# A change to a kernel

A Trainium2 kernel in raw Bass. Each change is traced through the code before it is run; then its result is given, and at the end why.

## The inputs

From the reference program:

~~~python
D_MODEL = 2048
BATCH = 1
SEQ = 256
DEPTH = 2
HEAD_DIM = 128
EPS = 1e-6
DN_QK_HEADS = 8
DN_V_HEADS = 16
DN_DK = 128
DN_DV = 128
DN_CONV = 4
DN_CHUNK = 64
SW_HEADS = 8
SW_PATTERNS = ((128, 1), (512, 4), (2048, 16))
SW_GROUPS = 3
SW_BLOCK = 128
ROPE_THETA = 500000.0
ROPE_DIM = HEAD_DIM // 4
SC_WIDTH = 3072
SC_CONV = 3
A_Q = DN_QK_HEADS * DN_DK
A_K = DN_QK_HEADS * DN_DK
A_V = DN_V_HEADS * DN_DV
A_Z = A_V
B_Q = SW_GROUPS * SW_HEADS * HEAD_DIM
B_K = SW_HEADS * HEAD_DIM
B_V = SW_HEADS * HEAD_DIM
B_Z = B_V
HYB_IN = A_Q + A_K + A_V + A_Z + 2 * DN_V_HEADS + B_Q + B_K + B_V + B_Z
HYB_MIX = A_V + B_V
N_EVEN = (DEPTH + 1) // 2
N_ODD = DEPTH // 2
DEPTH_2 = 1
SSM_WIDTH = D_MODEL // 2
SSM_GROUP = 16
SSM_GROUPS = SSM_WIDTH // SSM_GROUP
SSM_STATE = 64
DT_MIN = 0.001
DT_MAX = 0.1
ATTN_HEADS = 8
ATTN_WIDTH = ATTN_HEADS * HEAD_DIM
MOBA_BLOCK = 256
MOBA_TOPK = 3
Q_BLOCK = 128
REL_BUCKETS = 32
REL_MAX_DIST = 128
D_FF = 4 * D_MODEL
N_MOD = 6
NEG_INF = -1e30
def setup_inputs(seed=0):
    out = dict(first_inputs(seed))
    for name, value in second_inputs(seed + 1).items():
        if name != "x":
            out[name + "_2"] = value
    return out
def setup_inputs(seed=0):
    import zlib
    import numpy as np
    out = dict(_drawn_inputs(seed))
    spreads = {}
    factors = {'rel_bias_2': 3.609,
     'norm_mix_g_2': 8.0,
     'ssm_a_re_2': 64.0,
     'ssm_a_im_2': 64.0,
     'ssm_log_dt_2': 64.0,
     'ssm_b_re_2': 64.0,
     'ssm_b_im_2': 64.0,
     'ssm_c_re_2': 64.0,
     'ssm_c_im_2': 64.0,
     'w_glu_2': 2.712,
     'b_glu_2': 61.92,
     'norm_mlp_g_2': 6.132,
     'norm_final_g_2': 7.811}
    for name, (base, spread) in spreads.items():
        noise = np.random.default_rng([zlib.crc32(name.encode()), seed]).standard_normal(out[name].shape)
        drawn = base * np.exp(spread * noise) if base else spread * noise
        out[name] = __import__('jax').numpy.asarray(drawn.astype(out[name].dtype))
    for name, factor in factors.items():
        out[name] = (out[name] * factor).astype(out[name].dtype)
    return out
~~~

## The kernel

This version passes the check below. Parts that the changes do not touch are left out, as marked.

~~~python
import math
import numpy as np
import concourse.bass as bass
from concourse import mybir
P = 128
T = 256
D = 2048
KC = D // P
EPS = 1e-6
NEG = -1e30
F32 = mybir.dt.float32
F32R = mybir.dt.float32r
# ... lines 13 to 16 left out
V_HEADS = 16
# ... lines 18 to 26 left out
SLAB_N = 4
SLAB = SLAB_K * SLAB_N * P
# ... lines 29 to 34 stand in the diff
N_HYB = QK_HEADS * HYB_GROUPS_PER_HEAD
OUT_A_K, OUT_B_K = 16, 8
# ... lines 37 to 46 left out
CONST_WIDTHS = [
    ("ident", 128), ("upper", 128), ("ones", 128),
# ... lines 49 to 55 stand in the diff
    at, out = 0, {}
    for name, w in widths:
# ... lines 58 to 68 left out
def program(nc, stack, ins, out_d):
    base0 = 16512
    top = [base0]
    named = [0]
    def place(name, shape, dt=F32):
        n = 4
        for s in shape[1:]:
            n *= s
        n = (n + 31) // 32 * 32
        t = nc.alloc_sbuf_tensor_at(name, list(shape), dt, offset=top[0])
        top[0] += n
        assert top[0] <= 229368, (name, top[0])
        return t
# ... lines 82 to 85 left out
    xs = place("xs", [P, KC, 2 * T], F32R)
# ... lines 87 to 94 left out
    rn = place("rn", [P, 8])
    mhalf = place("mhalf", [P, 8])
    dnh = place("dnh", [P, 8])
    hid_at = top[0]
# ... lines 99 to 115 left out
    ident, upper, ones = C("ident"), C("upper"), C("ones")
    top[0] = arena + 16384
# ... lines 118 to 120 left out
    top[0] = arena
    hyc = place("hyc", [P, HYC_N])
    def H(name):
        at, w = HYC[name]
        return hyc[:, at:at + w]
    cb = place("cb", [P, 4, 4 + T])
    qkv = place("qkv", [P, 4, T])
# ... lines 128 to 132 left out
    gB = place("gB", [P, 4, P])
    eg = place("eg", [P, 2, P])
# ... lines 135 to 141 stand in the diff
    Xm = place("Xm", [P, 4, 64])
    vn0 = place("vn0", [P, 2, P])
# ... lines 144 to 147 left out
    gsel = place("gsel", [P, 4])
    gcum = place("gcum", [P, V_HEADS, 2])
    gnat = place("gnat", [P, V_HEADS, 2])
    ngcum = place("ngcum", [P, V_HEADS, 2])
    beta = place("beta", [P, V_HEADS, 2])
    bhalf = place("bhalf", [P, V_HEADS, 2])
    bexp = place("bexp", [P, V_HEADS, 2])
# ... lines 155 to 161 stand in the diff
    vnat = place("vnat", [P, T])
    bzs = place("bzs", [P, T])
    bth = place("bth", [P, T])
    yb = place("yb", [P, T])
# ... lines 166 to 174 stand in the diff
    uu = place("uu", [P, 4, T])
    pc = place("pc", [P, 4, 2 + T])
    yv = place("yv", [P, 4, T])
    sth = place("sth", [P, 4, T])
    sc_end = top[0]
    top[0] = x_at - 4 * (4 * SLAB + 512)
    ada_at = top[0]
# ... lines 182 to 184 left out
    top[0] = arena2
# ... lines 186 to 203 left out
    top[0] = hid_at
# ... lines 205 to 211 left out
    top[0] = hid_at + 24 * 2 * T * 4
# ... lines 213 to 225 left out
    top[0] = second
# ... lines 227 to 229 left out
    top[0] = hid_at + 24 * 2 * T * 4
# ... lines 231 to 240 left out
    top[0] = toep_at
    ATT_BUFS = ((qvs, mSb, mPT, mvn, my, msm), (place("qvs1", [P, 2, T]), place("mSb1", [P, 384]),
                place("mPT1", [P, 384]), place("mvn1", [P, T]), place("my1", [P, T]), place("msm1", [P, 8])))
    top[0] = second
# ... lines 245 to 249 left out
    def sem(name):
        return stack.enter_context(nc.semaphore(name))
    G = [stack.enter_context(nc.psum_tensor(f"gemm{n}", [P, 512], F32)) for n in range(4)]
    ps0, ps1, ps2, ps3 = [stack.enter_context(nc.psum_tensor(f"side{n}", [P, 512], F32)) for n in range(4)]
# ... lines 254 to 265 left out
    norm_sq, norm_sum, norm_var, norm_rn, norm_bc = (sem("norm_" + n) for n in ("sq", "sum", "var", "rn", "bc"))
    norm_y, norm_hi, xs_ready = sem("norm_y"), sem("norm_hi"), sem("xs_ready")
    dve_step, act_step, pool_step = sem("dve_step"), sem("act_step"), sem("pool_step")
    setup = sem("setup")
    Z = {}
    def S(name):
        if name not in Z:
            Z[name] = sem(name)
        return Z[name]
    def wait_lo(eng, q, slot):
        wait(eng, lo_ready[slot], q + 1)
    def walk(q0, nslabs, split, hook=None, slot0=0, pool=POOL_REST, after=None):
        for sl in range(nslabs):
            nxt = sl + AHEAD
            split(q0 + nxt // RING, nxt % RING, pool if after is None or nxt < nslabs else after)
            if hook is not None:
                hook(slot0 + 2 * sl)
                hook(slot0 + 2 * sl + 1)
    Q_OUTA = N_HYB * 2
# ... lines 285 to 301 left out
    G_MRG = G_QKV + 2
    G_WO = G_MRG + 12
# ... lines 304 to 315 stand in the diff
    ADA_2 = {2 * m: m for m in range(8)}
    ADA_3 = {3 * (m // 2) + m % 2: m for m in range(8)}
# ... lines 318 to 326 left out
    def four(ap):
        return ap.unsqueeze(1).to_broadcast([P, 4, ap.shape[1]])
    block = stack.enter_context(nc.Block())
    @block.sync
    def _(sp):
# ... lines 332 to 341 left out
        sp.dma_start(wab_at[:], ins["wab"]).then_inc(loads["hyb"], 16)
# ... lines 343 to 390 left out
    def _(pe):
        mm = nc.tensor.matmul
        def group(g, q0, nslabs, rhs, ready, hook=None, slot0=0):
            for sl in range(nslabs):
# ... lines 395 to 398 left out
                for n in range(SLAB_N):
                    if sl == 0:
                        wait(pe, bank_freed, 4 * g + n - 3)
                    for k in range(SLAB_K):
# ... lines 403 to 406 left out
                        mm(G[n][:, :], wh[:, slot, at:at + P], xk, start=first, stop=False,
                           skip_group_check=True)
                        op = mm(G[n][:, T:2 * T], wl[:, slot, at:at + P], xk[:, 0:T], start=False, stop=last,
                                skip_group_check=True)
# ... lines 411 to 423 left out
        def norm(n):
            wait(pe, norm_sq, SQ_BEFORE[n] + 4)
            for j in range(4):
                for c in range(2):
                    op = mm(ps0[:, c:c + 1], norm_bufs[n][0][:, j, c * P:(c + 1) * P], ones[:, 0:1],
                            start=(j == 0 and c == 0), stop=(j == 3), skip_group_check=True)
# ... lines 430 to 454 stand in the diff
                pe.wait_ge(S("d_sq"), it + 1)
                for a in range(2):
                    for c in range(2):
                        op = mm(ps0[:, 2 * a + c:2 * a + c + 1], sqq[:, a, c * P:(c + 1) * P], ones[:, 0:1],
                                start=True, stop=True)
                op.then_inc(S("p_norm"), 1)
# ... lines 461 to 477 stand in the diff
                pe.wait_ge(S("a_eg"), it + 1)
                for c in range(2):
                    nc.tensor.transpose(ps0[:, c * P:(c + 1) * P], qkv[:, 1, c * P:(c + 1) * P], ident)
                for j in range(4):
                    op = nc.tensor.transpose(ps1[:, j * P:(j + 1) * P],
                                             qkv[:, 2 + j // 2, (j % 2) * P:(j % 2 + 1) * P], ident)
                op.then_inc(S("p_nat"), 1)
            elif s == 4:
                pe.wait_ge(S("d_A"), it + 1)
                for j in range(4):
                    op = nc.tensor.transpose(ps2[:, j * P:(j + 1) * P], gB[:, j, :], ident)
                op.then_inc(S("p_AT"), 1)
            elif s < 23:
                lv, part = (s - 5) // 3 + 1, (s - 5) % 3
                b = 1 << lv
                if part == 0:
                    wait(pe, S("d_D"), 7 * it + lv)
                    if lv == 1:
                        pe.wait_ge(S("a_nat"), it + 1)
                    for j in range(4):
                        left = Dm[:, j, :].rearrange("p (m two b) -> p m two b", two=2, b=b)[:, :, 0, :]
                        op = mm(ps0[:, j * 64:(j + 1) * 64], AT[:, j, :], left, start=True, stop=True)
                    op.then_inc(S("p_X"), 1)
                elif part == 1:
# ... lines 502 to 504 left out
                    for j in range(4):
                        op = mm(ps0[:, 256 + j * 64:256 + (j + 1) * 64], Em[:, j, :], Xm[:, j, :], start=True, stop=True)
# ... lines 507 to 539 left out
            elif s == 27:
                pe.wait_ge(S("a_o"), it + 1)
                for j in range(4):
                    op = mm(ps2[:, j:j + 1], sqo[:, j, :], ones[:, 0:1], start=True, stop=True)
                op.then_inc(S("p_osum"), 1)
# ... lines 545 to 576 stand in the diff
                pe.wait_ge(S("b_p"), it + 1)
                for j in range(3):
                    op = nc.tensor.transpose(ps3[:, j * P:(j + 1) * P], Pb[:, j * P:(j + 1) * P], ident)
                op.then_inc(S("bp_pt"), 1)
            elif k == 7:
                pe.wait_ge(S("b_pt"), it + 1)
                mm(ps3[:, 0:T], vnat[:, 0:P], PT[:, 0:T], start=True, stop=False, skip_group_check=True)
                mm(ps3[:, P:T], vnat[:, P:T], PT[:, T:T + P], start=False, stop=True,
                   skip_group_check=True).then_inc(S("bp_o"), 1)
        def heads(it):
            def hook(slot):
                if slot in DELTA_AT:
                    delta(DELTA_AT[slot], it)
                if slot in ATTN_AT:
                    attn(ATTN_AT[slot], it)
            return hook
# ... lines 593 to 595 left out
        for gi in range(3):
            group(gi, 2 * gi, 8, xs_of, xs_wait(0), lambda slot: gates(GATE_PE.get(slot)), 16 * gi)
# ... lines 598 to 606 left out
        for gi in range(3):
# ... lines 608 to 635 left out
        def ssm(j):
            def hook(slot):
# ... lines 638 to 664 left out
        mm(ps0[0:8, :], rel_sb[:, :], L("onehot")[0:32, :], start=True, stop=True).then_inc(S("tp_set"), 1)
# ... lines 666 to 668 left out
        for n in range(4):
            if n >= 1:
                pe.wait_ge(S("t_set"), n + 1)
            mm(ps0[:, :], L("flip"), toep[:, 2 * n:2 * n + 2, :], start=True, stop=True).then_inc(S("tp_set"), 1)
# ... lines 673 to 723 left out
    def _(act):
        A = nc.scalar.activation
        steps = [0]
        def link(op):
            steps[0] += 1
            op.then_inc(act_step, 1)
            act.wait_ge(act_step, steps[0])
# ... lines 731 to 733 left out
        def split(q, slot, _):
# ... lines 735 to 737 left out
            A(wh[:, slot, :], raw[:, slot, :], ACT.Copy).then_inc(hi_ready, 1)
        def evac(g, q_end):
            for n in range(SLAB_N):
# ... lines 741 to 745 left out
                A(tmp[:, n, :], G[n][:, T:2 * T], ACT.Copy).then_inc(tmp_ready, 1)
        def norm(n, m=None):
# ... lines 748 to 753 left out
            for q in range(4):
                act.wait_ge(norm_y, 4 * m + q + 1)
                o = xs[:, 4 * q:4 * q + 4, 0:T]
                if shift_of(n) is None:
                    A(o, y[:, :, :], ACT.Copy).then_inc(norm_hi, 1)
# ... lines 759 to 763 left out
        for slot in range(AHEAD):
            split(0, slot, POOL_ALL)
        norm(0, 0)
# ... lines 767 to 783 stand in the diff
            if slot == 26:
                act.wait_ge(S("d_conv"), h + 1)
                A(th[:, :, :], qkv[:, :, :], ACT.Tanh, scale=0.5).then_inc(S("a_tanh"), 1)
            elif slot == 30:
                act.wait_ge(S("d_silu"), h + 1)
                A(sqq[:, 0:2, :], qkv[:, 0:2, :], ACT.Square).then_inc(S("d_sq"), 1)
        def delta(s, it):
# ... lines 791 to 802 left out
            elif s == 3:
                act.wait_ge(S("p_nat"), it + 1)
                for j in range(4):
                    v, c = j // 2, j % 2
                    A(kb[:, j, :], ps0[:, c * P:(c + 1) * P], ACT.Copy, scale=bexp[:, 2 * it + v, c:c + 1])
                    A(rhsv[:, j, :], ps1[:, j * P:(j + 1) * P], ACT.Copy, scale=bhalf[:, 2 * it + v, c:c + 1])
# ... lines 809 to 814 stand in the diff
                A(Em[:, :, :], ps1[:, :], ACT.Copy).then_inc(S("a_E"), 1)
            elif s == 23:
                act.wait_ge(S("p_v0"), it + 1)
                A(vn0[:, :, :], ps2[:, 0:2 * P], ACT.Copy)
                A(wTn[:, :, :], ps2[:, 2 * P:4 * P], ACT.Copy, scale=-1.0).then_inc(S("a_v0"), 1)
            elif s == 26:
                act.wait_ge(S("p_o"), it + 1)
                A(osb[:, :, :], ps1[:, :], ACT.Copy)
                A(sqo[:, :, :], ps1[:, :], ACT.Square).then_inc(S("a_o"), 1)
            elif s == 28:
                act.wait_ge(S("ya"), it + 1)
                A(hid[:, bass.ds(2 * it, 2), 0:T], yh[:, :, :].rearrange("p j i -> p (j i)"), ACT.Copy
                  ).then_inc(S("ya_hi"), 1)
        def attn(k, it):
# ... lines 829 to 838 stand in the diff
                  accum_out=smx[:, 3:4]).then_inc(S("ba_e"), 1)
            elif k == 6:
                act.wait_ge(S("bp_pt"), it + 1)
                A(PT[:, :], ps3[:, 0:384], ACT.Copy).then_inc(S("b_pt"), 1)
            elif k == 7:
                act.wait_ge(S("yb"), it + 1)
                A(hid[:, 16 + it, 0:T], yb[:, :], ACT.Copy).then_inc(S("yb_hi"), 1)
        def heads(it):
            def hook(slot):
                if slot in DELTA_AT:
                    delta(DELTA_AT[slot], it)
                if slot in ATTN_AT:
                    attn(ATTN_AT[slot], it)
# ... lines 852 to 858 stand in the diff
            conv(slot, 0)
        def both(h):
            before = heads(h - 1)
            def hook(slot):
                before(slot)
                conv(slot, h)
            return hook
        hyb(0, first_head)
# ... lines 867 to 873 stand in the diff
                act.dma_start(x[:], ins["x"]).then_inc(loads["xback"], 16)
            evac(G_OUTA + gi, Q_OUTA + 2 * gi + 2)
        with act.Fori(0, 4) as i:
            walk(Q_OUTB + i, 4, split)
# ... lines 878 to 880 left out
        with act.Fori(0, N_SC_ITER) as j:
# ... lines 882 to 887 left out
            A(hid[:, bass.ds(4 * j, 4), 0:T], yv[:, :, :], ACT.Copy).then_inc(S("sc_hi"), 1)
# ... lines 889 to 906 left out
        def ssm(j):
            def hook(slot):
                if slot == 0:
                    A(bs[:, 0, :], bb1[:, bass.ds(j * P, P)], ACT.Copy)
                    A(bs[:, 1, :], bb2[:, bass.ds(j * P, P)], ACT.Copy).then_inc(S("m_bs"), 1)
# ... lines 912 to 918 left out
        with act.Fori(0, SSM_CHUNKS) as j:
# ... lines 920 to 926 left out
            A(hid2[:, 16 + j, 0:T], uT[:, j, :], ACT.Copy).then_inc(S("m_hi"), 1)
        for i in range(2):
# ... lines 929 to 935 left out
            A(hid2[:, 4 * i:4 * i + 4, 0:T], uT[:, 4 * i:4 * i + 4, :], ACT.Copy).then_inc(S("glu_hi"), 1)
# ... lines 937 to 955 left out
        with act.Fori(0, B_HEADS // 2) as pair:
            for s in range(2):
                h, qv = 2 * pair + s, ATT_BUFS[s][0]
                A(qv[:, 0, :], att[:, 3 * h, :], ACT.Copy, scale=DK_SCALE)
                A(qv[:, 1, :], att[:, 3 * h + 2, :], ACT.Copy).then_inc(S("t_qv"), 1)
# ... lines 961 to 968 left out
            for s in range(2):
                h, pt = 2 * pair + s, ATT_BUFS[s][2]
                act.wait_ge(S("tp_pt"), h + 1)
                A(pt[:, :], ATT_BANKS[s][2][:, 0:384], ACT.Copy).then_inc(S("t_pt"), 1)
            for s in range(2):
                h, yh_ = 2 * pair + s, ATT_BUFS[s][4]
                act.wait_ge(S("t_y"), h + 1)
                A(hid2[:, 8 + h, 0:T], yh_[:, :], ACT.Copy).then_inc(S("t_hi"), 1)
        with act.Fori(0, 4) as i:
# ... lines 978 to 989 left out
            A(hid2[:, bass.ds(16 + 4 * i, 4), 0:T], macc[:, :, :], ACT.Copy).then_inc(S("mrg_hi"), 1)
# ... lines 991 to 994 left out
        with act.Fori(0, FF_QUARTERS) as c:
            with act.Fori(0, 4) as i:
# ... lines 997 to 999 left out
                A(hid2[:, bass.ds(4 * i, 4), 0:T], mt[:, :, :], ACT.Copy).then_inc(S("ff_hi"), 1)
# ... lines 1001 to 1004 left out
    def _(pool):
        def split(q, slot, mine):
# ... lines 1007 to 1011 left out
            nc.gpsimd.tensor_tensor(wl[:, slot, :], raw[:, slot, :], wh[:, slot, :].bitcast(F32),
                                    ALU.subtract).then_inc(lo_ready[slot], 1)
        def norm(n):
            pool.wait_ge(norm_var, n + 1)
            nc.gpsimd.tensor_tensor(rn[:, 0:2], nrm[:, 0:2], mhalf[:, 0:2], ALU.pow).then_inc(norm_rn, 1)
        def heads(it):
# ... lines 1018 to 1024 stand in the diff
                elif s == 27:
                    pool.wait_ge(S("d_onrm"), it + 1)
# ... lines 1027 to 1047 stand in the diff
        norm(1)
        with pool.Fori(0, 48) as i:
            walk(Q_SC + i, 4, split)
        with pool.Fori(0, 12) as i:
            walk(Q_SCOUT + i, 4, split)
# ... lines 1053 to 1056 left out
        def tables(j):
            def hook(slot):
# ... lines 1059 to 1088 left out
    def _(dve):
        tt, ts, stt = nc.vector.tensor_tensor, nc.vector.tensor_scalar, nc.vector.scalar_tensor_tensor
        steps = [0]
        def link(op):
            steps[0] += 1
            op.then_inc(dve_step, 1)
            dve.wait_ge(dve_step, steps[0])
# ... lines 1096 to 1098 left out
        def split(q, slot, pools):
# ... lines 1100 to 1104 left out
            tt(wl[:, slot, :], raw[:, slot, :], wh[:, slot, :].bitcast(F32), ALU.subtract).then_inc(lo_ready[slot], 1)
# ... lines 1106 to 1108 left out
        def added(g):
            dve.wait_ge(bank_freed, 4 * g + 4)
# ... lines 1111 to 1117 left out
        def norm(n, m, w, into=None):
# ... lines 1119 to 1126 left out
            ts(nrm[:, 0:2], ps0[:, 0:2], 1.0 / D, EPS, ALU.mult, ALU.add).then_inc(norm_var, 1)
# ... lines 1128 to 1168 left out
        def hc(t):
            return t[:, :, :].rearrange("p h c -> p c h")
# ... lines 1171 to 1202 stand in the diff
            if slot in TAP_AT:
                tap = TAP_AT[slot]
                if tap == 0:
                    added(3 * h)
# ... lines 1207 to 1217 left out
            elif slot == 28:
                dve.wait_ge(S("a_tanh"), h + 1)
                stt(qkv[:, :, :], th[:, :, :], 1.0, qkv[:, :, :], ALU.add, ALU.mult).then_inc(S("d_silu"), 1)
        def delta(s, it):
            if s == 0:
                dve.wait_ge(S("p_norm"), it + 1)
                ts(nrm[:, 0:4], ps0[:, 0:4], 4 * EPS, None, ALU.add).then_inc(S("d_nrm"), 1)
                dve.wait_ge(S("a_z"), it + 1)
                stt(zs[:, :, :], th[:, 2:4, :], 1.0, zz[:, :, :], ALU.add, ALU.mult)
            elif s == 1:
                dve.wait_ge(S("p_bc"), it + 1)
                stt(qkv[:, 0, :], qkv[:, 0, :], DK_SCALE, ps0[:, 0:T], ALU.mult, ALU.mult)
                tt(qkv[:, 1, :], qkv[:, 1, :], ps0[:, T:2 * T], ALU.mult).then_inc(S("d_qk"), 1)
                pv = ps1[:, :].rearrange("p (j i) -> p j i", j=4)
                tt(gA[:, :, :], pv, four(H("mask_t")), ALU.add)
                tt(gB[:, :, :], pv, four(H("mask_s")), ALU.add).then_inc(S("d_gm"), 1)
            elif s == 2:
                dve.wait_ge(S("p_kk"), it + 1)
# ... lines 1236 to 1254 stand in the diff
                b = 1 << lv
                if part == 0:
                    dve.wait_ge(S("p_X"), 6 * it + lv)
                    mask = H("levels")[:, (lv - 1) * 64:lv * 64]
                    tt(Xm[:, :, :], ps0[:, 0:256].rearrange("p (j i) -> p j i", j=4), four(mask), ALU.mult
                       ).then_inc(S("d_X"), 1)
                elif part == 1:
                    dve.wait_ge(S("p_DX"), 6 * it + lv)
                    left = Dm[:, :, :].rearrange("p j (m two b) -> p j m two b", two=2, b=b)[:, :, :, 0, :]
                    pv = ps0[:, 256:512].rearrange("p (j m b) -> p j m b", j=4, b=b)
                    tt(left, pv, left, ALU.add).then_inc(S("d_D"), 1)
# ... lines 1266 to 1273 left out
            elif s == 27:
                dve.wait_ge(S("p_osum"), it + 1)
                ts(nrm[:, 4:8], ps2[:, 0:4], 1.0 / P, EPS, ALU.mult, ALU.add).then_inc(S("d_onrm"), 1)
            elif s == 28:
                dve.wait_ge(S("p_obc"), it + 1)
                yf = yh[:, :, :].rearrange("p j i -> p (j i)")
                link(stt(yf, osb[:, :, :].rearrange("p j i -> p (j i)"), dnh[:, 0:1], ps2[:, :], ALU.mult, ALU.mult))
                tt(yf, yf, zs[:, :, :].rearrange("p v i -> p (v i)"), ALU.mult).then_inc(S("ya"), 1)
                dve.wait_ge(S("ya_hi"), it + 1)
                yv2 = yh[:, :, :].rearrange("p (v c) i -> p v (c i)", v=2)
# ... lines 1284 to 1317 stand in the diff
                dve.wait_ge(S("b_p2"), 2 * it + 1)
                tt(Pb[:, :], Pb[:, :], Sb[:, 2, :], ALU.add).then_inc(S("b_p2"), 1)
# ... lines 1320 to 1322 left out
            elif k == 7:
                dve.wait_ge(S("bp_o"), it + 1)
                stt(yb[:, :], ps3[:, 0:T], 0.5, bzs[:, :], ALU.mult, ALU.mult).then_inc(S("yb"), 1)
# ... lines 1326 to 1328 left out
        def heads(it):
            def hook(slot):
                if slot in DELTA_AT:
                    delta(DELTA_AT[slot], it)
                if slot in ATTN_AT:
                    attn(ATTN_AT[slot], it)
# ... lines 1335 to 1341 stand in the diff
                           (zz[:, n, :] if n < 2 else bb[:, n - 2, :]) if gi == 1 else bb[:, n + 2, :])
                    add(g, n, out)
        def first_head(slot):
            gates(GATE_DVE.get(slot))
            conv(slot, 0)
        def both(h):
            before = heads(h - 1)
            def hook(slot):
                before(slot)
                conv(slot, h)
            return hook
        hyb(0, first_head)
        dve.wait_ge(loads["hyb"], 32)
        with dve.Fori(1, QK_HEADS) as h:
            restart()
# ... lines 1357 to 1363 stand in the diff
                ts(smx[:, 0:1], smx[:, 0:1], 0.0, None, ALU.mult).then_inc(S("first_done"), 1)
# ... lines 1365 to 1367 left out
        with dve.Fori(0, 4) as i:
            restart()
            walk(Q_OUTB + i, 4, split)
# ... lines 1371 to 1385 left out
        def ada(g, m):
            dve.wait_ge(ada_in[m % ADA_RING], 16 * (2 * g + m // ADA_RING + 1))
            for k in range(2):
# ... lines 1389 to 1393 left out
                else:
                    stt(aacc[:, :], src, w, aacc[:, :], ALU.mult, ALU.add).then_inc(S("ada_used"), 1)
                    dve.wait_ge(S("ada_used"), 8 * g + m + 1)
        def beside(g, at, first=0):
            def hook(slot):
# ... lines 1399 to 1401 left out
        def ada_out(g):
            dve.wait_ge(S("ada_sum"), g + 1)
            tt(mod[:, bass.ds(4 * g, 4)], ps2[:, 0:4], V("b_ada", 4 * g, 4), ALU.add).then_inc(S("ada_mod"), 1)
        with dve.Fori(0, N_SC_ITER) as j:
            restart()
            for gi in range(4):
# ... lines 1408 to 1425 left out
                elif gi == 3:
                    dve.wait_ge(S("sca_t"), j + 1)
                    link(stt(cc[:, :, :], sth[:, :, :], 1.0, cc[:, :, :], ALU.add, ALU.mult))
                    stt(yv[:, :, :], yv[:, :, :], 0.5, cc[:, :, :], ALU.mult, ALU.mult).then_inc(S("sc_y"), 1)
# ... lines 1430 to 1435 left out
        R = [trg[:, r, :] for r in range(8)]
# ... lines 1437 to 1473 left out
        with dve.Fori(0, 4) as i:
# ... lines 1475 to 1479 left out
            tt(x[:, bass.ds(4 * i, 4), :], x[:, bass.ds(4 * i, 4), :], uu[:, :, :], ALU.add).then_inc(x_ready, 1)
# ... lines 1481 to 1550 left out
        def ssm(j):
            def hook(slot):
# ... lines 1553 to 1574 left out
        with dve.Fori(0, SSM_CHUNKS) as j:
# ... lines 1576 to 1581 left out
            stt(yt[:, :], uT[:, j, :], V("ssm_d", j, 1), ps2[:, 0:T], ALU.mult, ALU.add).then_inc(S("m_y"), 1)
# ... lines 1583 to 1605 left out
        tt(bvec[:, :], ps0[0:8, :], L("negrow")[0:8, :], ALU.add).then_inc(S("t_set"), 1)
# ... lines 1607 to 1681 left out
        with dve.Fori(0, FF_QUARTERS) as c:
            restart()
            link(nc.vector.memset(macc[:, :, :], 0.0))
            with dve.Fori(0, 4) as i:
# ... lines 1686 to 1690 left out
                stt(mt[:, :, :], fx[:, :, :], 0.0, fx[:, :, :], ALU.max, ALU.mult).then_inc(S("ff"), 1)
# ... lines 1692 to 1700 left out
def _pad_cols(a, n=P):
    out = np.zeros((n, a.shape[1]), np.float32)
    out[:a.shape[0]] = a
    return out
def constant_tables():
# ... lines 1706 to 1714 left out
    nm0 = -((r // 2 == c // 2) & (r == c + 1)).astype(f)
# ... lines 1716 to 1718 left out
    for window, dil in ((128, 1), (512, 4), (2048, 16)):
        rel = q - k
        ok = (rel >= 0) & (rel % dil == 0) & (rel <= window)
        m = np.where(ok, 0.0, NEG).astype(f)
        blocks += [m[0:P, 0:P], m[P:, 0:P], m[P:, P:]]
    half = 16
# ... lines 1725 to 1739 stand in the diff
    nf = np.maximum(n, 1).astype(f)
    large = 16 + (np.log(nf / f(16)) / f(math.log(128 / 16)) * f(16)).astype(np.int32)
    bucket = np.where(n < 16, n, np.minimum(large, 31))
    onehot = ((np.arange(32)[:, None] == bucket[None, :]) & (rel >= 0)[None, :]).astype(f)
    negrow = np.tile(np.where(rel >= 0, 0.0, NEG).astype(f)[None, :], (8, 1))
    top = (i < 64)
# ... lines 1746 to 1754 left out
        out.append(np.ascontiguousarray(np.concatenate([tabs[name] for name, _ in widths], 1), dtype=f))
# ... lines 1756 to 1763 left out
def lay_out(i):
# ... lines 1765 to 1768 left out
    for h in range(QK_HEADS):
        qkv = [h, 8 + h, 16 + 2 * h, 17 + 2 * h]
# ... lines 1771 to 1837 left out
~~~

## The check

Each version is built for the chip and then run in the instruction-level simulator with its race detector on. The run must end, and the outputs must be finite and agree with the reference within bounds. A version can fail by a data race, a semaphore race, a deadlock, NaN or inf, wrong values, a read of memory that it has not written, or a refusal by the build. The simulator fills memory that was never written with NaN and refuses most reads of bytes that still belong to an earlier tile. The race detector takes semaphore waits and drains, with what follows from them, as order. Queue order serves between TensorE's matmuls and transposes, except in the row-tile case below; on another engine it does not order a compute instruction's write after an earlier compute instruction's read, whatever the distance. It also counts as data races, when nothing orders them, two engines on one PSUM bank and 32-partition quadrant, reads included; two matmuls from different row tiles of one tiling mode into one bank and quadrant; and two Pool instructions in which different Q7 cores both read or both write the same 16 partitions, the cores being counted from each operand's start partition. A wait on an engine's compute instruction covers its earlier compute instructions. Most reads of SBUF or PSUM bytes last written under another tensor's name are refused, padding included.

## Change 1, to the kernel above

~~~diff
--- before.py
+++ after.py
@@ -29,6 +29,7 @@
 RING = 4
 AHEAD = 3
 POOL_ALL = (0, 1, 2, 3)
+POOL_NONE = ()
 POOL_REST = (1, 3)
 KSLABS = KC // SLAB_K
 HYB_GROUPS_PER_HEAD = 3
@@ -49,7 +50,7 @@
 ]
 HYB_CONST_WIDTHS = [
     ("mask_t", 128), ("mask_s", 128), ("nm0", 128), ("nm0t", 128), ("levels", 6 * 64),
-    ("att_mask", 3 * 384), ("cos", 256), ("sin", 256), ("rot", 32),
+    ("att_mask", 3 * 384), ("cos", 256), ("sin", 256), ("sel", 32),
 ]
 LATE_CONST_WIDTHS = [("flip", 128), ("onehot", 512), ("negrow", 512), ("emask", 8), ("sgn", 1), ("nsgn", 1)]
 def offsets(widths):
@@ -135,7 +136,6 @@
     kb = place("kb", [P, 4, P])
     kd = place("kd", [P, 2, P])
     rhsv = place("rhsv", [P, 4, P])
-    wab_off = top[0]
     AT = place("AT", [P, 4, P])
     Dm = place("Dm", [P, 4, P])
     Em = place("Em", [P, 4, P])
@@ -155,7 +155,7 @@
     kdecf = place("kdecf", [P, V_HEADS, 2])
     gt = place("gt", [P, 6, 2 * V_HEADS])
     bb = place("bb", [P, 6, T])
-    rb = place("rb", [32, 2, T])
+    rb = nc.alloc_sbuf_tensor_at("rb", [32, 4, T], F32, offset=top[0])
     Sb = place("Sb", [P, PATTERNS, 384])
     Pb = place("Pb", [P, 384])
     PT = place("PT", [P, 384])
@@ -166,9 +166,10 @@
     smx = place("smx", [P, 8])
     osb, sqo = AT, Dm
     yh = kb
-    wab_at = nc.alloc_sbuf_tensor_at("wab", [P, KC, 32], F32, offset=wab_off)
-    wabh = nc.alloc_sbuf_tensor_at("wabh", [P, KC, 32], F32R, offset=wab_off + 2048)
-    wabl = nc.alloc_sbuf_tensor_at("wabl", [P, KC, 32], F32R, offset=wab_off + 4096)
+    gates_at = hid_at + 8 * 2 * T * 4
+    wab2 = nc.alloc_sbuf_tensor_at("wab2", [P, KC, P], F32R, offset=gates_at)
+    wab_at = nc.alloc_sbuf_tensor_at("wab", [P, KC, 32], F32, offset=gates_at + KC * P * 4)
+    gsum = nc.alloc_sbuf_tensor_at("gsum", [64, 2 * T], F32, offset=gates_at + KC * (P + 32) * 4)
     top[0] = arena
     top[0] = arena
     cc = place("cc", [P, 4, T])
@@ -304,12 +305,13 @@
     G_FF = G_WO + 4
     assert Q_END * 4 == ins["stream"].shape[0] - RING
     DELTA_AT = {1 + int(s * 1.55): s for s in range(29)}
-    ATTN_AT = {**{3 + 4 * k: k for k in range(8)}, 25: 8}
+    ATTN_AT = {3: 0, 6: 1, 11: 2, 16: 3, 21: 4, 26: 5, 31: 6, 36: 7}
+    HALVES = [*range(16, 32), *range(0, 16)]
     outa_chunks = list(range(0, 12)) + list(range(16, 20))
     outb_chunks = list(range(12, 16)) + list(range(20, 24))
     TAP_AT = {17: 0, 19: 1, 21: 2, 23: 3}
-    GATE_PE, GATE_ACT = {33: 0, 39: 1}, {18: 0, 35: 1, 37: 2, 41: 3}
-    GATE_DVE = {20: 0, 34: 1, 36: 2, 38: 3, 40: 4, 42: 5}
+    GATE_PE, GATE_ACT = {24: 0, 31: 1, 39: 2}, {12: 0, 35: 1, 37: 2, 41: 3}
+    GATE_DVE = {14: 0, 27: 1, 34: 2, 36: 3, 38: 4, 40: 5, 42: 6}
     TABLE_AT = {s: g for g, s in enumerate((0, 1, 3, 4, 6, 8, 9, 11))}
     SCAN_AT = {s: g for g, s in enumerate((2, 3, 5, 6, 8, 10, 11, 13))}
     SUM_AT = {5: (0,), 6: (1,), 8: (2,), 10: (3,), 11: (4,), 13: (5,), 15: (6, 7)}
@@ -430,25 +432,29 @@
             op.then_inc(norm_sum, 1)
             wait(pe, norm_rn, n + 1)
             for c in range(2):
-                op = mm(ps1[:, c * P:(c + 1) * P], rn[:, c:c + 1].to_broadcast([P, P]), ident, start=True, stop=True)
+                op = nc.tensor.transpose(ps1[:, c * P:(c + 1) * P], rn[:, c:c + 1].to_broadcast([P, P]), ident)
             op.then_inc(norm_bc, 1)
         def gates(step):
             if step == 0:
+                pe.wait_ge(S("l_half"), 2)
                 pe.wait_ge(S("gate_dve"), 1)
-                for c in range(2):
-                    for k in range(KC):
-                        lh = xs[:, k, c * P:(c + 1) * P]
-                        ll = xs[:, k, T + c * P:T + (c + 1) * P]
-                        o = ps0[:, 32 * c:32 * c + 32]
-                        mm(o, lh, wabh[:, k, :], start=(k == 0), stop=False, skip_group_check=True)
-                        mm(o, lh, wabl[:, k, :], start=False, stop=False, skip_group_check=True)
-                        op = mm(o, ll, wabh[:, k, :], start=False, stop=(k == KC - 1), skip_group_check=True)
+                for k in range(KC):
+                    op = mm(ps0[:, :], wab2[:, k, :], xs[:, k, :], start=(k == 0), stop=(k == KC - 1))
                 op.then_inc(S("gate_pe"), 1)
             elif step == 1:
-                pe.wait_ge(S("gate_dve"), 4)
+                pe.wait_ge(S("gate_dve"), 2)
                 for c in range(2):
-                    mm(ps1[:, 16 * c:16 * c + 16], upper, gnat[:, :, c], start=True, stop=True)
-                    op = mm(ps1[:, 32 + 16 * c:48 + 16 * c], ones, gnat[:, :, c], start=True, stop=True)
+                    o = ps1[:, 32 * c:32 * c + 32]
+                    mm(o, gsum[0:64, c * P:(c + 1) * P], H("sel")[0:64, :], start=True, stop=False,
+                       skip_group_check=True)
+                    op = mm(o, gsum[0:32, T + c * P:T + (c + 1) * P], H("sel")[0:32, :], start=False, stop=True,
+                            skip_group_check=True)
+                op.then_inc(S("gate_pe"), 1)
+            elif step == 2:
+                pe.wait_ge(S("gate_dve"), 5)
+                for c in range(2):
+                    mm(ps0[:, 16 * c:16 * c + 16], upper, gnat[:, :, c], start=True, stop=True)
+                    op = mm(ps0[:, 32 + 16 * c:48 + 16 * c], ones, gnat[:, :, c], start=True, stop=True)
                 op.then_inc(S("gate_pe"), 1)
         def delta(s, it):
             if s == 0:
@@ -461,17 +467,15 @@
             elif s == 1:
                 pe.wait_ge(S("l_rn"), it + 1)
                 for j in range(4):
-                    mm(ps0[:, j * P:(j + 1) * P], rn[:, j:j + 1].to_broadcast([P, P]), ident, start=True, stop=True)
+                    nc.tensor.transpose(ps0[:, j * P:(j + 1) * P], rn[:, j:j + 1].to_broadcast([P, P]), ident)
                 for j in range(4):
-                    op = mm(ps1[:, j * P:(j + 1) * P], gsel[:, j:j + 1].to_broadcast([P, P]), upper,
-                            start=True, stop=True)
+                    op = nc.tensor.transpose(ps1[:, j * P:(j + 1) * P], gsel[:, j:j + 1].to_broadcast([P, P]), ident)
                 op.then_inc(S("p_bc"), 1)
             elif s == 2:
                 pe.wait_ge(S("d_qk"), it + 1)
                 for c in range(2):
-                    kc_ = qkv[:, 1, c * P:(c + 1) * P]
-                    mm(ps2[:, c * P:(c + 1) * P], kc_, kc_, start=True, stop=True)
-                    op = mm(ps2[:, (2 + c) * P:(3 + c) * P], kc_, qkv[:, 0, c * P:(c + 1) * P], start=True, stop=True)
+                    qk_ = ps2[:, :].rearrange("p (a c i) -> p a c i", a=2, c=2)[:, :, c, :]
+                    op = mm(qk_, qkv[:, 1, c * P:(c + 1) * P], qkv[:, 0:2, c * P:(c + 1) * P], start=True, stop=True)
                 op.then_inc(S("p_kk"), 1)
             elif s == 3:
                 pe.wait_ge(S("d_gm"), it + 1)
@@ -545,32 +549,26 @@
             elif s == 28:
                 pe.wait_ge(S("l_orn"), it + 1)
                 for j in range(4):
-                    op = mm(ps2[:, j * P:(j + 1) * P], rn[:, 4 + j:5 + j].to_broadcast([P, P]), ident,
-                            start=True, stop=True)
+                    op = nc.tensor.transpose(ps2[:, j * P:(j + 1) * P], rn[:, 4 + j:5 + j].to_broadcast([P, P]), ident)
                 op.then_inc(S("p_obc"), 1)
         def attn(k, it):
-            if k < 2:
+            if k == 1:
                 pe.wait_ge(bank_freed, 12 * it + 12)
-                if k == 1:
-                    pe.wait_ge(S("b_rope"), 2 * it + 1)
-                mm(ps3[0:32, :], H("rot"), bb[:, 2 * k:2 * k + 2, :], start=True, stop=True
-                   ).then_inc(S("bp_rope"), 1)
-            elif k == 2:
-                pe.wait_ge(S("b_rope"), 2 * it + 2)
                 for c in range(2):
                     op = nc.tensor.transpose(ps3[:, c * P:(c + 1) * P], bb[:, 4, c * P:(c + 1) * P], ident)
                 op.then_inc(S("bp_vn"), 1)
-            elif k == 3:
+            elif k == 2:
                 pe.wait_ge(S("b_vn"), it + 1)
+                pe.wait_ge(S("b_rope"), it + 1)
                 for a in range(PATTERNS):
                     op = mm(ps3[:, a * P:(a + 1) * P], bb[:, a, 0:P], bb[:, 3, 0:P], start=True, stop=True)
                 op.then_inc(S("bp_s"), 1)
-            elif k == 4:
+            elif k == 3:
                 pe.wait_ge(S("b_s"), 3 * it + 1)
                 for a in range(2):
                     op = mm(ps3[:, a * T:(a + 1) * T], bb[:, a, P:T], bb[:, 3, :], start=True, stop=True)
                 op.then_inc(S("bp_s"), 1)
-            elif k == 5:
+            elif k == 4:
                 pe.wait_ge(S("b_s"), 3 * it + 2)
                 mm(ps3[:, 0:T], bb[:, 2, P:T], bb[:, 3, :], start=True, stop=True).then_inc(S("bp_s"), 1)
             elif k == 6:
@@ -767,17 +765,17 @@
         def gates(step):
             if step == 0:
                 act.wait_ge(loads["hyb"], 32)
-                A(wabh[:, :, :], wab_at[:, :, :], ACT.Copy).then_inc(S("gate_act"), 1)
+                A(wab2[:, :, 0:32], wab_at[:, :, :], ACT.Copy).then_inc(S("gate_act"), 1)
             elif step == 1:
-                act.wait_ge(S("gate_dve"), 2)
+                act.wait_ge(S("gate_dve"), 3)
                 A(gt[:, 1, :], gt[:, 0, :], ACT.Exp, scale=-1.0).then_inc(S("gate_act"), 1)
                 A(gt[:, 3, :], gt[:, 2, :], ACT.Exp, scale=-1.0).then_inc(S("gate_act"), 1)
                 A(gt[:, 5, :], V("a_log"), ACT.Exp).then_inc(S("gate_act"), 1)
             elif step == 2:
-                act.wait_ge(S("gate_dve"), 3)
+                act.wait_ge(S("gate_dve"), 4)
                 A(gt[:, 3, :], gt[:, 3, :], ACT.Ln).then_inc(S("gate_act"), 1)
             elif step == 3:
-                act.wait_ge(S("gate_dve"), 5)
+                act.wait_ge(S("gate_dve"), 6)
                 A(bexp[:, :, :], gcum[:, :, :], ACT.Exp).then_inc(S("gate_act"), 1)
                 A(kdecf[:, :, :], kdecf[:, :, :], ACT.Exp).then_inc(S("gate_act"), 1)
         def conv(slot, h):
@@ -809,6 +807,9 @@
                 for v in range(2):
                     op = A(kd[:, v, :], ps0[:, 0:P], ACT.Copy, scale=kdecf[:, 2 * it + v, 0:1])
                 op.then_inc(S("a_nat"), 1)
+            elif s == 4:
+                act.wait_ge(S("p_AT"), it + 1)
+                A(AT[:, :, :], ps2[:, :], ACT.Copy).then_inc(S("a_AT"), 1)
             elif 5 <= s < 23 and (s - 5) % 3 == 2:
                 lv = (s - 5) // 3 + 1
                 act.wait_ge(S("p_E"), 6 * it + lv)
@@ -829,10 +830,10 @@
             if k == 0:
                 act.wait_ge(bank_freed, 12 * it + 12)
                 A(bth[:, :], bb[:, 5, :], ACT.Tanh, scale=0.5).then_inc(S("ba_z"), 1)
-            elif k == 2:
+            elif k == 1:
                 act.wait_ge(S("bp_vn"), it + 1)
                 A(vnat[:, :], ps3[:, 0:T], ACT.Copy).then_inc(S("b_vn"), 1)
-            elif k == 5:
+            elif k == 4:
                 act.wait_ge(S("b_mx"), it + 1)
                 A(Sb[:, :, 0:P], Sb[:, :, 0:P], ACT.Exp, bias=smx[:, 0:1], accum_out=smx[:, 2:3])
                 A(Sb[:, :, P:3 * P], Sb[:, :, P:3 * P], ACT.Exp, bias=smx[:, 1:2],
@@ -852,7 +853,7 @@
             return hook
         def hyb(h, hook=None):
             for gi in range(3):
-                walk(6 * h + 2 * gi, 8, split, hook, 16 * gi, POOL_ALL)
+                walk(6 * h + 2 * gi, 8, split, hook, 16 * gi, POOL_NONE)
                 evac(3 * h + gi, 6 * h + 2 * gi + 2)
         def first_head(slot):
             gates(GATE_ACT.get(slot))
@@ -867,7 +868,7 @@
         with act.Fori(1, QK_HEADS) as h:
             hyb(h, both(h))
         for gi in range(4):
-            walk(Q_OUTA + 2 * gi, 8, split, heads(7) if gi < 3 else None, 16 * gi, POOL_ALL,
+            walk(Q_OUTA + 2 * gi, 8, split, heads(7) if gi < 3 else None, 16 * gi, POOL_NONE,
                  None if gi < 3 else POOL_REST)
             if gi == 3:
                 act.wait_ge(S("first_done"), 1)
@@ -1018,7 +1019,7 @@
             def hook(slot):
                 s = DELTA_AT.get(slot)
                 if s == 0:
-                    nc.gpsimd.tensor_copy(gsel[:, :], gcum_g(it))
+                    nc.gpsimd.tensor_copy(gsel[:, :], gcum[:, bass.ds(2 * it, 2), :])
                     pool.wait_ge(S("d_nrm"), it + 1)
                     nc.gpsimd.tensor_tensor(rn[:, 0:4], nrm[:, 0:4], mhalf[:, 0:4], ALU.pow
                                             ).then_inc(S("l_rn"), 1)
@@ -1027,21 +1028,20 @@
                     nc.gpsimd.tensor_tensor(rn[:, 4:8], nrm[:, 4:8], mhalf[:, 4:8], ALU.pow
                                             ).then_inc(S("l_orn"), 1)
             return hook
-        def gcum_g(it):
-            return gnat[:, bass.ds(2 * it, 2), :]
         nc.gpsimd.memset(mhalf[:, :], -0.5).then_inc(S("l_half"), 1)
-        pool.wait_ge(S("l_half"), 1)
+        nc.gpsimd.memset(wab2[:, :, 64:P].bitcast(F32), 0.0).then_inc(S("l_half"), 1)
+        pool.wait_ge(S("l_half"), 2)
         for slot in range(AHEAD):
             split(0, slot, POOL_ALL)
         norm(0)
         for gi in range(3):
-            walk(2 * gi, 8, split, pool=POOL_ALL)
-        pool.wait_ge(S("gate_pe"), 2)
+            walk(2 * gi, 8, split, pool=POOL_NONE)
+        pool.wait_ge(S("gate_dve"), 6)
         with pool.Fori(1, QK_HEADS) as h:
             for gi in range(3):
-                walk(6 * h + 2 * gi, 8, split, heads(h - 1), 16 * gi, POOL_ALL)
+                walk(6 * h + 2 * gi, 8, split, heads(h - 1), 16 * gi, POOL_NONE)
         for gi in range(4):
-            walk(Q_OUTA + 2 * gi, 8, split, heads(7) if gi < 3 else None, 16 * gi, POOL_ALL,
+            walk(Q_OUTA + 2 * gi, 8, split, heads(7) if gi < 3 else None, 16 * gi, POOL_NONE,
                  None if gi < 3 else POOL_REST)
         with pool.Fori(0, 4) as i:
             walk(Q_OUTB + i, 4, split)
@@ -1171,32 +1171,35 @@
         def gates(step):
             if step == 0:
                 dve.wait_ge(S("gate_act"), 1)
-                tt(wabl[:, :, :], wab_at[:, :, :], wabh[:, :, :].bitcast(F32), ALU.subtract
+                tt(wab2[:, :, 32:64], wab_at[:, :, :], wab2[:, :, 0:32].bitcast(F32), ALU.subtract
                    ).then_inc(S("gate_dve"), 1)
             elif step == 1:
                 dve.wait_ge(S("gate_pe"), 1)
-                pv = ps0[:, 0:64].rearrange("p (c a h) -> p c a h", c=2, a=2)
+                nc.vector.tensor_copy(gsum[:, :], ps0[0:64, :]).then_inc(S("gate_dve"), 1)
+            elif step == 2:
+                dve.wait_ge(S("gate_pe"), 2)
+                pv = ps1[:, 0:64].rearrange("p (c a h) -> p c a h", c=2, a=2)
                 link(nc.vector.tensor_copy(ch(0), pv[:, :, 0, :]))
                 link(tt(ch(4), pv[:, :, 1, :], V("dt_bias").rearrange("p (c h) -> p c h", c=2), ALU.add))
                 stt(gt[:, 2, :], gt[:, 4, :], -1.0, gt[:, 4, :], ALU.mult, ALU.max).then_inc(S("gate_dve"), 1)
-            elif step == 2:
+            elif step == 3:
                 dve.wait_ge(S("gate_act"), 4)
                 ts(gt[:, 3, :], gt[:, 3, :], 1.0, None, ALU.add).then_inc(S("gate_dve"), 1)
                 link(ts(gt[:, 1, :], gt[:, 1, :], 1.0, None, ALU.add))
                 link(nc.vector.reciprocal(gt[:, 1, :], gt[:, 1, :]))
                 link(nc.vector.tensor_copy(hc(beta), ch(1)))
                 link(ts(bhalf[:, :, :], beta[:, :, :], 0.5, None, ALU.mult))
-            elif step == 3:
+            elif step == 4:
                 dve.wait_ge(S("gate_act"), 5)
                 link(stt(gt[:, 4, :], gt[:, 4, :], 0.0, gt[:, 3, :], ALU.max, ALU.add))
                 stt(hc(gnat), ch(5), -1.0, ch(4), ALU.mult, ALU.mult).then_inc(S("gate_dve"), 1)
-            elif step == 4:
-                dve.wait_ge(S("gate_pe"), 2)
-                pg = ps1[:, 0:64].rearrange("p (a c h) -> p a c h", a=2, c=2)
+            elif step == 5:
+                dve.wait_ge(S("gate_pe"), 3)
+                pg = ps0[:, 0:64].rearrange("p (a c h) -> p a c h", a=2, c=2)
                 link(nc.vector.tensor_copy(hc(gcum), pg[:, 0]))
                 link(ts(ngcum[:, :, :], gcum[:, :, :], -1.0, None, ALU.mult))
                 tt(hc(kdecf), pg[:, 1], hc(gcum), ALU.subtract).then_inc(S("gate_dve"), 1)
-            elif step == 5:
+            elif step == 6:
                 dve.wait_ge(S("gate_act"), 7)
                 link(tt(bexp[:, :, :], bexp[:, :, :], beta[:, :, :], ALU.mult))
         def conv(slot, h):
@@ -1236,19 +1239,19 @@
                 dve.wait_ge(S("a_dec"), it + 1)
                 for j in range(4):
                     v, c = j // 2, j % 2
-                    stt(gB[:, j, :], ps2[:, c * P:(c + 1) * P], beta[:, 2 * it + v, c:c + 1], gB[:, j, :],
+                    stt(gB[:, j, :], ps2[:, (2 + c) * P:(3 + c) * P], beta[:, 2 * it + v, c:c + 1], gB[:, j, :],
                         ALU.mult, ALU.mult)
                 two = gA[:, :, :].rearrange("p (v c) i -> p v (c i)", v=2)
-                tt(two, ps2[:, 2 * P:4 * P].unsqueeze(1).to_broadcast([P, 2, 2 * P]), two, ALU.mult)
+                tt(two, ps2[:, 0:2 * P].unsqueeze(1).to_broadcast([P, 2, 2 * P]), two, ALU.mult)
                 tt(qe[:, :, :], qkv[:, 0, P:T].unsqueeze(1).to_broadcast([P, 2, P]), eg[:, :, :], ALU.mult
                    ).then_inc(S("d_A"), 1)
+            elif s == 3:
+                dve.wait_ge(S("d_A"), it + 1)
+                link(tt(Dm[:, :, :], gB[:, :, :], four(H("nm0")), ALU.mult))
+                tt(Dm[:, :, :], Dm[:, :, :], four(ident), ALU.add)
             elif s == 4:
-                dve.wait_ge(S("p_AT"), it + 1)
-                pv = ps2[:, :].rearrange("p (j i) -> p j i", j=4)
-                nc.vector.tensor_copy(AT[:, :, :], pv)
-                tt(Dm[:, :, :], gB[:, :, :], four(H("nm0")), ALU.mult)
-                link(tt(Em[:, :, :], pv, four(H("nm0t")), ALU.mult))
-                tt(Dm[:, :, :], Dm[:, :, :], four(ident), ALU.add)
+                dve.wait_ge(S("a_AT"), it + 1)
+                link(tt(Em[:, :, :], AT[:, :, :], four(H("nm0t")), ALU.mult))
                 tt(Em[:, :, :], Em[:, :, :], four(ident), ALU.add).then_inc(S("d_D"), 1)
             elif 5 <= s < 23:
                 lv, part = (s - 5) // 3 + 1, (s - 5) % 3
@@ -1284,34 +1287,33 @@
                 low(hid[:, bass.ds(2 * it, 2), T:2 * T], yv2, hid[:, bass.ds(2 * it, 2), 0:T]
                     ).then_inc(S("ya_lo"), 1)
         def attn(k, it):
-            if k < 2:
-                dve.wait_ge(S("bp_rope"), 2 * it + k + 1)
-                two = bb[0:32, 2 * k:2 * k + 2, :]
-                cosb, sinb = (H(n)[0:32, :].unsqueeze(1).to_broadcast([32, 2, T]) for n in ("cos", "sin"))
-                tt(rb[:, :, :], ps3[0:32, :].rearrange("p (a i) -> p a i", a=2), sinb, ALU.mult)
-                tt(two, two, cosb, ALU.mult).then_inc(S("b_cos"), 1)
-                dve.wait_ge(S("b_cos"), 2 * it + k + 1)
-                tt(two, two, rb[:, :, :], ALU.add).then_inc(S("b_rope"), 1)
-                if k == 0:
-                    dve.wait_ge(S("ba_z"), it + 1)
-                    stt(bzs[:, :], bth[:, :], 1.0, bb[:, 5, :], ALU.add, ALU.mult)
-            elif k in (3, 4, 5):
-                dve.wait_ge(S("bp_s"), 3 * it + k - 2)
+            if k == 0:
+                added(3 * it + 2)
+                qk = bb[0:32, 0:4, :]
+                cosb, sinb = (H(n)[0:32, :].unsqueeze(1).to_broadcast([32, 4, T]) for n in ("cos", "sin"))
+                dve.wait_ge(S("ba_z"), it + 1)
+                link(stt(bzs[:, :], bth[:, :], 1.0, bb[:, 5, :], ALU.add, ALU.mult))
+                link(nc.vector.stream_shuffle(rb[:, :, :], qk, HALVES))
+                tt(qk, qk, cosb, ALU.mult)
+                link(tt(rb[:, :, :], rb[:, :, :], sinb, ALU.mult))
+                tt(qk, qk, rb[:, :, :], ALU.add).then_inc(S("b_rope"), 1)
+            elif k in (2, 3, 4):
+                dve.wait_ge(S("bp_s"), 3 * it + k - 1)
                 m = H("att_mask").rearrange("p (a i) -> p a i", a=3)
-                if k == 3:
+                if k == 2:
                     sel, pv = (slice(0, 3), slice(0, P)), ps3[:, 0:384].rearrange("p (a i) -> p a i", a=3)
-                elif k == 4:
+                elif k == 3:
                     sel, pv = (slice(0, 2), slice(P, 3 * P)), ps3[:, :].rearrange("p (a i) -> p a i", a=2)
                 else:
                     sel, pv = (slice(2, 3), slice(P, 3 * P)), ps3[:, 0:T].unsqueeze(1)
                 stt(Sb[:, sel[0], sel[1]], pv, DK_SCALE, m[:, sel[0], sel[1]], ALU.mult, ALU.add
                     ).then_inc(S("b_s"), 1)
-                if k == 5:
+                if k == 4:
                     dve.wait_ge(S("b_s"), 3 * it + 3)
                     nc.vector.tensor_reduce(smx[:, 0:1], Sb[:, :, 0:P], AX.XY, ALU.max, negate=True)
                     nc.vector.tensor_reduce(smx[:, 1:2], Sb[:, :, P:3 * P], AX.XY, ALU.max, negate=True
                                             ).then_inc(S("b_mx"), 1)
-            elif k == 8:
+            elif k == 5:
                 dve.wait_ge(S("ba_e"), it + 1)
                 nc.vector.reciprocal(smx[:, 4:6], smx[:, 2:4])
                 tt(Pb[:, :], Sb[:, 0, :], Sb[:, 1, :], ALU.add).then_inc(S("b_p2"), 1)
@@ -1335,7 +1337,7 @@
             return hook
         def hyb(h, hook=None):
             for gi in range(3):
-                walk(6 * h + 2 * gi, 8, split, hook, 16 * gi, POOL_ALL)
+                walk(6 * h + 2 * gi, 8, split, hook, 16 * gi, POOL_NONE)
                 g = 3 * h + gi
                 for n in range(4):
                     out = (cb[:, n, 4:4 + T] if gi == 0 else
@@ -1357,7 +1359,7 @@
             hyb(h, both(h))
         restart()
         for gi in range(4):
-            walk(Q_OUTA + 2 * gi, 8, split, heads(7) if gi < 3 else None, 16 * gi, POOL_ALL,
+            walk(Q_OUTA + 2 * gi, 8, split, heads(7) if gi < 3 else None, 16 * gi, POOL_NONE,
                  None if gi < 3 else POOL_REST)
             if gi == 3:
                 dve.wait_ge(S("ya_lo"), 8)
@@ -1725,15 +1727,12 @@
     inv = np.power(f(500000.0), -np.arange(half, dtype=f) * f(2.0) / f(32))
     ang = (np.arange(T, dtype=f)[:, None] * inv[None, :]).astype(f)
     cos, sin = np.cos(ang).astype(f).T, np.sin(ang).astype(f).T
-    rot = np.zeros((32, 32), f)
-    for d in range(half):
-        rot[d + half, d] = -1.0
-        rot[d, d + half] = 1.0
+    sel = (np.arange(64)[:, None] % 32 == np.arange(32)[None, :]).astype(f)
     hyc = {
         "mask_t": np.where(c >= r, 0.0, NEG).astype(f), "mask_s": np.where(c < r, 0.0, -NEG).astype(f),
         "nm0": nm0, "nm0t": nm0.T, "levels": np.concatenate(levels, 1),
         "att_mask": np.concatenate(blocks, 1), "cos": _pad_cols(np.concatenate([cos, cos])),
-        "sin": _pad_cols(np.concatenate([sin, sin])), "rot": _pad_cols(rot),
+        "sin": _pad_cols(np.concatenate([-sin, sin])), "sel": _pad_cols(sel),
     }
     rel = 255 - np.arange(512)
     n = np.maximum(rel, 0)
~~~

### Trace

1. Hunks in order.
- `POOL_NONE = ()` replaces `POOL_ALL` in the hybrid and `Q_OUTA` walks on ACT, Pool and DVE, so DVE makes the `wl` splits.
- Constant `rot` becomes `sel` (same width 32); the first half of `sin` is negated.
- `rb` becomes [32,4,T], allocated at `top[0]` with no advance, so it lies over `Sb`.
- `wab2`, `wab`, `gsum` are placed at `gates_at` inside the `hid` region; `wabh` and `wabl` go.
- `ATTN_AT` and `GATE_*` get new slots; `HALVES` is new.
- PE: broadcast matmuls become transposes; the gates take three steps (`ps0`, `ps1`, `ps0`); the `ps2` kk/qk matmuls are fused with a strided output; the rope matmuls are removed.
- ACT: `gate_dve` counts move up by one; new `AT` copy with `a_AT`; attn steps renumbered.
- Pool: `gsel` comes from `gcum`; memset of `wab2[:, :, 64:P]`; waits `gate_dve` 6.
- DVE: `gsum` copy; `Dm` moves to s=3 and `Em` is built from `AT`; rope by `stream_shuffle` into `rb`.

2. Gate counts. `gate_dve` rises at DVE steps 0..5 to 1 (lo half), 2 (`gsum`), 3, 4, 5 (`gnat`), 6 (`kdecf`). PE waits 1, 2, 5; ACT waits 3, 4, 6; Pool waits 6. `gate_pe` rises to 1, 2, 3 and DVE waits 1, 2, 3. Slot chain: ACT 12, DVE 14, PE 24, DVE 27, PE 31, DVE 34, ACT 35, DVE 36, ACT 37, DVE 38, PE 39, DVE 40, ACT 41, DVE 42. Each producer has the lower slot. PE step 2 rewrites `ps0` after `gate_dve` 5, which covers the `gsum` read at count 2. The counts agree.

3. Gate arithmetic. `ps0` rows 0:32 hold wh·[xh|xl] and rows 32:64 hold wl·[xh|xl]. `sel` sums rows m and m+32 for the xh columns; the second matmul adds rows 0:32 of the xl columns. That yields the three old terms. The second matmul has 32 rows against 64, both from row 0, so the same row position is used. Group c=0 ends before the `start=True` of c=1 clears the bits, so no open group is broken.

4. Bytes of `wab2`. It is 8192 bytes at `hid_at`+16384, `wab` 2048, `gsum` 2048: `hid` chunks 8..13 at 2048 bytes each. Head `it` writes chunks 2it, 2it+1 and 16+it, so chunk 8 is first written by head 4, long after the gates. Columns 0:32 come from ACT, 32:64 from DVE, 64:128 from the Pool memset, and PE waits `l_half` 2. The memset writes a float32r matmul operand through `.bitcast(F32)`; whether the builder accepts that, the Trainium skill does not say. What else lies there when the `wab` DMA lands is in lines left out.

5. `gsel`. The old matmul with `upper` formed the cumulative sum of `gnat`; a transpose of the broadcast `gcum` column gives the same row. Pool waits `gate_dve` 6, which follows the linked `gcum` copy. In `delta(2)`, `qk_` puts q·k at columns c·128 and k·k at 256+c·128, and DVE now reads `(2 + c) * P` for `gB` and `0:2 * P` for `gA`. The layouts match.

6. `Dm` at s=3 and `AT` at s=4. `sqo` is `Dm` and `osb` is `AT`. Is the previous head finished with them? DVE s=27 waited `p_osum`, which follows the PE read of `sqo` and `a_o`, so the `Dm` write is ordered. DVE read `osb` at s=28 before `ya`, which ACT waited for, so the ACT write of `AT` is ordered. `d_D` at s=4 follows a link after the last `Dm` add. On `ps2`, the ACT read ends with `a_AT`, DVE waits for it, and `d_D` carries that to PE. Closed.

7. `rb` against `Sb`, order. `rb` covers 4·256·4 = 4096 bytes on partitions 0..31; `Sb` covers 3·384·4 = 4608 bytes from the same offset.
- The shuffle writes `rb` at slot 3 of head it. The last `Sb` reads of head it−1 are the DVE adds at k=5; later `link` waits on DVE cover them, including the link on `bzs` just before the shuffle. The ACT exp writes are covered by `ba_e`.
- The first `Sb` write at k=2 waits `bp_s`, and PE k=2 now waits `b_rope` it+1, which the last reader of `rb` increments. Ordered.

8. `rb` against `Sb`, names. Is any byte read under the other name? The shuffle writes all of `rb` before the sin multiply reads it. `Sb` is written at k=2 (`0:3`, `0:P`), k=3 (`0:2`, `P:3P`) and k=4 (`2:3`, `P:3P`), which is all 3×384 columns on 128 partitions, before the reduces at k=4. Every read follows a write under its own name.

9. Rope neighbours on DVE. The shuffle reads `qk` and is linked before `tt(qk, qk, cosb)` overwrites it. That multiply is unlinked, but the link on the next instruction covers it before the final add. `HALVES` gives out[i] = x[i+16] for i<16, times −sin, and x[i−16] times +sin: the old `rot` result. `added(3 * it + 2)` waits 12·it+12, the same count PE used. All inputs start at partition 0.

10. Attention on `ps3`, with the removed waits `bp_rope` and `b_cos`. PE k=1 writes `ps3` after `bank_freed` ≥ 12·it+12 only. The previous reader is DVE k=7 of head it−1 at slot 36, which precedes the adds ending that group; the old k=0 relied on this wait too, and the `add` body is left out. ACT copies `vnat` and raises `b_vn` before PE k=2. `bp_s` waits run 3it+1, +2, +3 (it=0: 1, 2, 3; it=7: 22, 23, 24). ACT's k=0 read of `bb[:, 5]` is read against read with DVE.

11. Deadlock through the splits. In the hybrid walks DVE now makes every `lo_ready`, three slabs ahead. DVE at slot 3 waits `ba_z` from ACT slot 3, which needs only the last group's adds. DVE slot 11 waits PE slot 11, which needs `b_vn` (ACT slot 6) and `b_rope` (slot 3). DVE s=4 at slot 7 waits ACT slot 7, which waits PE slot 7 and `d_A` from slot 4. No wait points to a later slot. `lo_ready[slot]` at the handover from Pool's first three splits is incremented again only after the ring turns; those waits are left out.

12. Weighing. No printed line gives a fault. The riskiest new access is `rb` over `Sb`, closed by `pe.wait_ge(S("b_rope"), it + 1)` and by the full rewrite of `Sb`. What remains open is the builder's handling of the broadcast transposes, the shuffle on a 3-D pattern, the strided PSUM output and the bitcast memset. The forecast is a pass.

Verdict before the run: it passes the check (chance of passing: 62 in 100).

### Result

The version passed the check. It also gave the right result on a Trainium2 chip.

## Why change 1 passed

A near version failed with a data race:

~~~text
PsumBankConflict: PSUM bank conflict (core 0): DVE READ(side2) and the earlier Activation READ(side2) both use PSUM bank 6, partitions 0-31, and nothing orders them: the earlier instruction is Activation instruction #79 and engine DVE is only synchronized with Activation instructions through #77.
Prior Instruction I-6777 : ACT Activation wait:S[p_AT]>=R[Activation_Activation___fori_6648_i_snap_6651] out=[dt.float32@AT_82_set:[[512, 128], [1, 512]]] in=[dt.float32@side2_set:[[512, 128], [1, 512]], 0, 1, 0] func=ActivationFunctionType.Copy  update:S[a_AT]++1
[cut]
~~~

From that version to this one:

~~~diff
--- before.py
+++ after.py
@@ -499,5 +499,4 @@
                     if lv == 1:
                         pe.wait_ge(S("a_nat"), it + 1)
-                        pe.wait_ge(S("a_AT"), it + 1)
                     for j in range(4):
                         left = Dm[:, j, :].rearrange("p (m two b) -> p m two b", two=2, b=b)[:, :, 0, :]
@@ -1252,7 +1251,6 @@
                 tt(Dm[:, :, :], Dm[:, :, :], four(ident), ALU.add)
             elif s == 4:
-                dve.wait_ge(S("p_AT"), it + 1)
-                pv = ps2[:, :].rearrange("p (j i) -> p j i", j=4)
-                link(tt(Em[:, :, :], pv, four(H("nm0t")), ALU.mult))
+                dve.wait_ge(S("a_AT"), it + 1)
+                link(tt(Em[:, :, :], AT[:, :, :], four(H("nm0t")), ALU.mult))
                 tt(Em[:, :, :], Em[:, :, :], four(ident), ALU.add).then_inc(S("d_D"), 1)
             elif 5 <= s < 23:
@@ -1294,10 +1292,10 @@
                 qk = bb[0:32, 0:4, :]
                 cosb, sinb = (H(n)[0:32, :].unsqueeze(1).to_broadcast([32, 4, T]) for n in ("cos", "sin"))
+                dve.wait_ge(S("ba_z"), it + 1)
+                link(stt(bzs[:, :], bth[:, :], 1.0, bb[:, 5, :], ALU.add, ALU.mult))
                 link(nc.vector.stream_shuffle(rb[:, :, :], qk, HALVES))
                 tt(qk, qk, cosb, ALU.mult)
                 link(tt(rb[:, :, :], rb[:, :, :], sinb, ALU.mult))
                 tt(qk, qk, rb[:, :, :], ALU.add).then_inc(S("b_rope"), 1)
-                dve.wait_ge(S("ba_z"), it + 1)
-                stt(bzs[:, :], bth[:, :], 1.0, bb[:, 5, :], ALU.add, ALU.mult)
             elif k in (2, 3, 4):
                 dve.wait_ge(S("bp_s"), 3 * it + k - 1)
~~~

The most fragile place is `ps2` at delta step s=4. PE transposes `gB` into `ps2` and raises `p_AT`. The change adds a ScalarE reader, `A(AT[:, :, :], ps2[:, :], ACT.Copy).then_inc(S("a_AT"), 1)`, and removes VectorE's two reads of the bank, the copy into `AT` and the `pv` multiply. VectorE now runs `dve.wait_ge(S("a_AT"), it + 1)` and builds `Em` from `AT` in SBUF, so one engine reads the bank in that step. The same wait carries the `AT` write to PE, through `d_D` and `wait(pe, S("d_D"), 7 * it + lv)`.

The near version kept `dve.wait_ge(S("p_AT"), it + 1)` and read `pv` from `ps2`. Both engines were released by `p_AT`, and nothing ordered one after the other. The message names the ScalarE side: I-6777 waits on `p_AT`, reads `side2` and writes `AT`. The VectorE instruction is cut; it is likely `tt(Em[:, :, :], pv, four(H("nm0t")), ALU.mult)`. Its `pe.wait_ge(S("a_AT"), it + 1)` held only PE.

The rule is in the message and in the Trainium skill, "PSUM — Partial Sum Buffer": two engines on one bank and 32-partition quadrant collide, read against read included, and colliding readers mostly get wrong data on the chip. In the kernel before the change VectorE alone read `ps2` at s=4.

The trace in hindsight. The forecast was right. Step 6 decided it: "the ACT read ends with `a_AT`, DVE waits for it", though it did not state the bank rule, and step 12 ranked `rb` over `Sb` as the riskier access. Steps 4, 10 and 11 rested on left-out lines: the region under the `wab` DMA, the `add` body, the `lo_ready` waits. The build, the simulator pass and the chip result settle the doubts of step 12: the broadcast transposes, the 3-D `stream_shuffle`, the strided `qk_` output and the bitcast memset were accepted and gave right values.

To carry over. When a PSUM evacuation moves from VectorE to ScalarE, list every remaining reader of that bank: two engines released by the same TensorE semaphore, with nothing ordering one after the other, collide on one bank and 32-partition quadrant even if both only read. Check that the second engine waits on the first engine's increment or takes its input from the SBUF copy.
